# A change to a kernel

A Trainium2 kernel in Tile. Each change is traced through the code before it is run; then its result is given, and at the end why.

## The inputs

From the reference program:

~~~python
D_MODEL = 1024
BATCH = 1
SEQ = 1024
DEPTH = 1
CHUNK = 64
D_MIX = D_MODEL
HEAD_DIM = 64
N_HEADS_A = 8
N_HEADS_B = 8
D_A = N_HEADS_A * HEAD_DIM
D_B = N_HEADS_B * HEAD_DIM
SG_BLOCK = 128
Q_BLOCK = 128
D_FF = 2816
CONV_W = 3
EPS = 1e-6
D_IN = 2 * D_A + 3 * D_B + N_HEADS_B
DEPTH_2 = 2
GRID_W = 64
CTX_LEN = 256
A_HEADS = D_MODEL // (2 * HEAD_DIM)
A_WIDTH = A_HEADS * 2 * HEAD_DIM
A_IN_WIDTH = 4 * A_WIDTH
B_HEADS = D_MODEL // HEAD_DIM
B_KV_HEADS = 4
B_GROUP = B_HEADS // B_KV_HEADS
B_WIDTH = B_HEADS * HEAD_DIM
B_KV_WIDTH = B_KV_HEADS * HEAD_DIM
B_IN_WIDTH = 2 * B_WIDTH + 2 * B_KV_WIDTH
MIX_WIDTH = A_WIDTH
WINDOW = 128
BAND = Q_BLOCK + 2 * WINDOW
ROPE_THETA = 10000.0
NORM_EPS = 1e-6
SUBLN_EPS = 1e-5
NEG_INF = -1e30
ATTN_SCALE = HEAD_DIM ** -0.5
N_A_LAYERS = (DEPTH_2 + 1) // 2
N_B_LAYERS = DEPTH_2 // 2
_drawn_inputs = setup_inputs
def setup_inputs(seed=0):
    out = dict(first_inputs(seed))
    for name, value in second_inputs(seed + 1).items():
        if name != "x":
            out[name + "_2"] = value
    return out
def setup_inputs(seed=0):
    import zlib
    import numpy as np
    out = dict(_drawn_inputs(seed))
    spreads = {}
    factors = {'norm_mix_g': 3.295,
     'sg_ln_g': 7.86,
     'norm_ffn_g': 4.504,
     'b_conv': 4.303,
     'norm_final_g': 2.705,
     'b_mod_2': 4.468,
     'norm_g_2': 5.507,
     'a_lambda_q1_2': 7.545,
     'a_lambda_k1_2': 8.0,
     'a_subln_g_2': 7.719,
     'b_sink_2': 8.0,
     'final_g_2': 2.742}
    for name, (base, spread) in spreads.items():
        noise = np.random.default_rng([zlib.crc32(name.encode()), seed]).standard_normal(out[name].shape)
        drawn = base * np.exp(spread * noise) if base else spread * noise
        out[name] = __import__('jax').numpy.asarray(drawn.astype(out[name].dtype))
    for name, factor in factors.items():
        out[name] = (out[name] * factor).astype(out[name].dtype)
    return out
~~~

## The kernel

This version passes the check below. Parts that the changes do not touch are left out, as marked.

~~~python
from contextlib import ExitStack
import numpy as np
import concourse.bass as bass
import concourse.tile as tile
from concourse import mybir
F32 = mybir.dt.float32
F32R = mybir.dt.float32r
AF = mybir.ActivationFunctionType
ALU = mybir.AluOpType
AX = mybir.AxisListType
PSUM = bass.MemoryType.PSUM
DRAM = bass.MemoryType.DRAM
P = 128
T = 1024
D = 1024
KC = D // P
NB = T // P
CTX = 256
TT = CTX + T
# ... lines 20 to 22 left out
BIG_NEG = -3.0e38
# ... lines 24 to 26 left out
def body(tc, a, stop=None):
    nc = tc.nc
    top = ExitStack()
    with top:
        cp = top.enter_context(tc.tile_pool(name="const", bufs=1))
        ps = top.enter_context(tc.tile_pool(name="ps", bufs=1, space=PSUM))
        dr = top.enter_context(tc.tile_pool(name="dr", bufs=1, space=DRAM))
        prog = Prog(tc, nc, a, cp, ps, dr, stop)
        prog.run()
        prog.xpool.close()
        prog.wstack.close()
def weave(*lists):
    steps = sorted(((i + 0.5) / len(l), j, i) for j, l in enumerate(lists) for i in range(len(l)))
    for _, j, i in steps:
        lists[j][i]()
class Prog:
    def __init__(self, tc, nc, a, cp, ps, dr, stop):
        self.tc, self.nc, self.a, self.cp, self.ps, self.dr, self.stop = tc, nc, a, cp, ps, dr, stop
    def pool(self, name, bufs=1, side=None):
        return self.tc.tile_pool(name=name, bufs=bufs, side=side, reuse_waits="tile")
    def big(self):
        return self.ps.tile([P, 1024], F32, tag="big", name="big", bufs=2)
    def sm(self):
        return self.ps.tile([P, 512], F32, tag="sm", name="sm", bufs=3)
    def acc(self):
        return self.ps.tile([P, 512], F32, tag="acc", name="accp", bufs=1)
# ... lines 53 to 75 stand in the diff
            self.mods.append(self.cp.tile([P, 24, 2], F32, name=f"mod{l}"))
        self.bmod = [self.const(f"b_mod{l}", (P, 24)) for l in range(2)]
# ... lines 78 to 113 stand in the diff
            nc.scalar.copy(hi, tp)
            self.lo(nc.vector, lo, tp, hi)
            return
        t = pool.tile([P, 512], F32, tag="tt", name="tt", bufs=3)
        tv = t[:, 0:w]
        if len(tp.shape) == 3:
            tv = tv.rearrange("p (j q) -> p j q", j=tp.shape[1])
        nc.scalar.copy(tv, tp)
        if mode == 3:
            z = self.zero[:, 0:w]
            if len(tp.shape) == 3:
                z = z.rearrange("p (j q) -> p j q", j=tp.shape[1])
            nc.gpsimd.tensor_tensor(hi, tv, z, ALU.add)
# ... lines 127 to 138 stand in the diff
        out = self.sm()
        for t in range(n):
            self.nc.tensor.matmul(out[:, t:t + 1], acc[:, t * P:(t + 1) * P], self.ones[:, 0:1], start=True, stop=True)
        return out[:, 0:n]
    def rsqrt_tok(self, r, ms, div, eps):
        nc = self.nc
        nc.vector.tensor_scalar(r, ms, 1.0 / div, eps, op0=ALU.mult, op1=ALU.add)
        nc.scalar.activation(r, r, AF.Sqrt)
        nc.vector.reciprocal(r, r)
    def rows(self, pool, r, n):
        tp = self.sm()
        self.nc.tensor.transpose(tp[0:n, 0:P], r, self.ident)
        t = pool.tile([10, P], F32, tag="rows", name="rows", bufs=2)
# ... lines 152 to 156 left out
    def bcast(self, pool, out, r, n):
        t = self.rows(pool, r, n)
        for b0 in range(0, n, 4):
            b1 = min(b0 + 4, n)
            b = self.sm()
            self.spread(b, t, n, b0, b1)
            self.nc.scalar.copy(out[:, b0 * P:b1 * P], b[:, 0:(b1 - b0) * P])
    def dump(self, key):
        if self.stop == key:
            for k in range(KC):
                self.nc.sync.dma_start(self.a["out"][:, k, :], self.X[k])
# ... lines 168 to 177 left out
            return
        self.layer0()
        if self.dump("l0"):
            return
        self.layer1()
        if self.dump("l1"):
            return
        self.final()
    def mix(self):
        nc, a = self.nc, self.a
        self.xpool = ExitStack()
        qd = self.dr.tile([8, 2, 64, T], F32, name="qd")
# ... lines 190 to 201 stand in the diff
                    tp = self.sm()
                    for b in range(4):
                        nc.tensor.transpose(tp[:, b * P:(b + 1) * P], u[:, b0 + b, c * P:(c + 1) * P], self.ident)
# ... lines 205 to 214 stand in the diff
                    box["w"] = self.weights(a["w_out"][n][:, 0:4, :], [P, 4, P])
                wh, wl = box["w"]
                o = self.sm()
                sl = slice(h * 512, (h + 1) * 512)
                for i in range(4):
                    for j, (w, m) in enumerate(((wh, ca[i][0]), (wh, ca[i][1]), (wl, ca[i][0]))):
# ... lines 221 to 227 stand in the diff
                nc.scalar.copy(hi, ob[c])
                self.lo((nc.gpsimd, nc.vector)[c % 2], lo, ob[c], hi)
                cb.append((hi, lo))
            for n in range(KC):
                wh, wl = self.weights(a["w_out"][n][:, 4:8, :], [P, 4, P])
                o = self.big()
                self.gemm2(o, wh, wl, [x[0] for x in cb], [x[1] for x in cb])
                nc.vector.tensor_tensor(self.X[n], o, self.X[n], ALU.add)
    def gemm2(self, o, wh, wl, mh, ml):
        nc = self.nc
        n = len(mh)
        for i in range(n):
            for j, (w, m) in enumerate(((wh, mh[i]), (wh, ml[i]), (wl, mh[i]))):
                for h in (0, 512):
                    nc.tensor.matmul(o[:, h:h + 512], w[:, i, :], m[:, h:h + 512],
                                     start=(i == 0 and j == 0), stop=(i == n - 1 and j == 2))
    def mix_in(self, up, u, qd, kd, vd, cd):
        nc, a = self.nc, self.a
        with ExitStack() as st:
            hp = st.enter_context(self.pool("H"))
            hh = [hp.tile([P, T], F32R, name=f"hh{k}") for k in range(KC)]
            hl = [hp.tile([P, T], F32R, name=f"hl{k}") for k in range(KC)]
            rb = hp.tile([P, T], F32, name="rb")
# ... lines 251 to 277 stand in the diff
                fp = s2.enter_context(self.pool("fp"))
                lng = up.tile([P, 512], F32, name="lng")
                nc.gpsimd.dma_start(lng, a["ln_g"][0:1, :].broadcast_to([P, 512]))
                sgb = up.tile([P, 8], F32, name="sgb")
                nc.gpsimd.dma_start(sgb, a["sg_b"])
                sgh = up.tile([P, 8, P], F32R, name="sgh")
# ... lines 284 to 293 stand in the diff
                    v3 = vt.rearrange("p (h d) -> p h d", h=8)
                    nc.vector.reduce_sum(st_m[:, t, :], v3, axis=AX.X)
                    nc.vector.tensor_scalar(st_m[:, t, :], st_m[:, t, :], -1.0 / 64, None, op0=ALU.mult)
                    c3 = vc.rearrange("p (h d) -> p h d", h=8)
# ... lines 298 to 305 stand in the diff
                    nc.scalar.activation(vf, vf, AF.Sqrt)
                    nc.vector.reciprocal(vf, vf)
                    for t in range(t0, t0 + 4):
                        vc = vcs[t]
# ... lines 310 to 320 stand in the diff
                    v3 = vb.rearrange("p (h d) -> p h d", h=8)
# ... lines 322 to 344 stand in the diff
                    zh = fp.tile([P, T], F32R, tag="zh", name="zh", bufs=1)
                    zl = fp.tile([P, T], F32R, tag="zl", name="zl", bufs=1)
                    z = fp.tile([P, T], F32, tag="z", name="z", bufs=1)
                    nc.vector.tensor_tensor(z, o, rb, ALU.mult)
                    nc.scalar.copy(zh, z)
                    self.lo(nc.vector, zl, z, zh)
                    d = qd if n < 4 else kd
# ... lines 352 to 359 stand in the diff
        nc.gpsimd.dma_start(fb, self.a["f_b"])
        z = fp.tile([8, T], F32, tag="fz", name="fz")
        for h in (0, 1):
            sl = slice(h * 512, (h + 1) * 512)
            nc.scalar.copy(z[:, sl], o[h][32:40, :])
# ... lines 365 to 372 stand in the diff
        nc.vector.tensor_scalar(z, z, fb, 0.0, op0=ALU.add, op1=ALU.min)
        nc.vector.scalar_tensor_tensor(s, w, -1.0, s, op0=ALU.add, op1=ALU.add)
        nc.scalar.activation(c, w, AF.Ln)
        nc.vector.tensor_scalar(w, w, -1.0, 2.0, op0=ALU.mult, op1=ALU.add)
        nc.vector.tensor_tensor(s, s, w, ALU.mult)
        nc.vector.tensor_tensor(c, c, s, ALU.subtract)
        nc.vector.tensor_tensor(c, c, z, ALU.add)
        nc.vector.memset(w, 1.0)
# ... lines 381 to 395 stand in the diff
                v = sp.tile([P, NB, P], F32R, tag="v", name="v")
                bias = sp.tile([P, T], F32, tag="bias", name="bias")
                bd = sp.tile([P, NB, P], F32, tag="bd", name="bd", bufs=1)
                nc.sync.dma_start(q1.bitcast(F32), qd[h].rearrange("a d t -> (a d) t"))
                for x in (0, 64):
                    nc.sync.dma_start(k1[x:x + 64, :].bitcast(F32), kd[h, 0])
                    nc.sync.dma_start(k2[x:x + 64, :].bitcast(F32), kd[h, 1])
                nc.sync.dma_start(v.bitcast(F32), vd[h])
# ... lines 404 to 409 stand in the diff
    def fox_head(self, ap, head, state, obs):
        nc = self.nc
        h, q1, k1, k2, v, bias, bd = head
# ... lines 413 to 419 stand in the diff
                def one(j):
                    if j == 0:
                        box["o"] = self.acc()
                    o = box["o"]
                    x = P if j == nj - 1 else 0
                    for e in range(2):
                        nc.tensor.matmul(o[:, x:256], v[:, j, :], pt[j // 4][e][:, j % 4, x:256],
                                         start=(j == 0 and e == 0), stop=(j == nj - 1 and e == 1))
                def put():
                    o = box["o"]
                    t = ap.tile([64, 256], F32, tag="ot", name="ot")
                    nc.scalar.copy(t, o[64:128, 0:256])
                    r0 = 64 * (h % 2)
                    nc.vector.tensor_tensor(ob[r0:r0 + 64, i2 * 256:(i2 + 1) * 256], o[0:64, 0:256], t, ALU.add)
                return [lambda j=j: one(j) for j in range(nj)] + [put]
            for b in range(2):
                i = 2 * i2 + b
                p, steps = self.fox_rows(ap, i, q1, k1, k2, bias, bd)
                self.fox_slot(ap, state, steps)
                state["tr"] = [lambda j0=j0, p=p, i=i, b=b, pt=pt: self.fox_tr(ap, p, i, b, pt, j0) for j0 in range(0, i + 1, 4)]
                if b == 1:
                    state["next"] = av()
    def fox_slot(self, ap, state, steps):
        last = not steps
        av = state["av"]
# ... lines 445 to 451 stand in the diff
        if state["next"]:
            state["av"], state["next"] = state["next"], []
        if last:
            weave(state["av"])
    def fox_tr(self, ap, p, i, b, pt, j0):
        w = min(4, i + 1 - j0)
        tp = self.sm()
        for j in range(w):
            self.nc.tensor.transpose(tp[:, j * P:(j + 1) * P], p[:, (j0 + j) * P:(j0 + j + 1) * P], self.ident)
        t3 = tp[:, 0:w * P].rearrange("p (j q) -> p j q", j=w)
        dst = (slice(None), slice(0, w), slice(b * P, (b + 1) * P))
        self.split_t(ap, 0, t3, pt[j0 // 4][0][dst], pt[j0 // 4][1][dst], w * P)
    def fox_rows(self, ap, i, q1, k1, k2, bias, bd):
# ... lines 465 to 467 left out
        s = self.big()
# ... lines 469 to 476 left out
        def qk(c0, c1):
            for km, kk in enumerate((k1, k2)):
                nc.tensor.matmul(s[:, off + c0:off + c1], q1[:, i * P:(i + 1) * P], kk[:, c0:c1],
                                 start=(km == 0), stop=(km == 1))
        def soft():
            nc.vector.tensor_tensor_reduce(p[:, m:n], s[:, off + m:off + n], bd[:, i, :], op0=ALU.add, op1=ALU.max,
                                           scale=1.0, scalar=BIG_NEG, accum_out=mx[:, 0:1])
            if m:
                nc.vector.tensor_tensor_reduce(p[:, 0:m], s[:, off:off + m], bias[:, 0:m], op0=ALU.add, op1=ALU.max,
                                               scale=1.0, scalar=BIG_NEG, accum_out=mx[:, 1:2])
# ... lines 487 to 489 left out
            nc.scalar.activation(p[:, 0:n], p[:, 0:n], AF.Exp, bias=nb, scale=0.125, accum_out=r)
# ... lines 491 to 493 left out
        last = steps[-1]
        steps[-1] = lambda: (last(), soft())
        return p, steps
    def ffn(self):
        nc, a = self.nc, self.a
        with ExitStack() as st:
            hp = st.enter_context(self.pool("H2"))
            hh = [hp.tile([P, T], F32R, name=f"fh{k}") for k in range(KC)]
            hl = [hp.tile([P, T], F32R, name=f"fl{k}") for k in range(KC)]
            rb = hp.tile([P, T], F32, name="rb_ffn")
            g = self.cols["g_ffn"]
            with self.pool("sq2") as sq:
                acc = sq.tile([P, T], F32, name="acc2")
                for k in range(KC):
                    nc.scalar.activation(hh[k], self.X[k], AF.Identity, scale=g[:, k:k + 1])
                    nc.vector.scalar_tensor_tensor(hl[k], self.X[k], g[:, k:k + 1], hh[k].bitcast(F32),
                                                   op0=ALU.mult, op1=ALU.subtract)
                    self.sumsq(sq, acc, self.X[k], k, T)
                rt = sq.tile([P, NB], F32, name="rt_ffn")
                self.rsqrt_tok(rt, self.tok_sum(acc, NB), D, 1e-6)
                self.bcast(sq, rb, rt, NB)
            cw = hp.tile([P, 2 * FF_PAIRS, 4], F32, name="cw")
            nc.gpsimd.dma_start(cw, a["conv"])
            wp = st.enter_context(self.pool("wff"))
            yp = st.enter_context(self.pool("yff"))
            steps = self.mod_steps(0, yp)
            def up(n):
                wh, wl = self.weights(a["w_up"][n], [P, KC, P])
                o = self.big()
                self.gemm2(o, wh, wl, hh, hl)
                y = yp.tile([P, T], F32, tag="y", name="y", bufs=2)
                c = yp.tile([P, T], F32, tag="c", name="c", bufs=3)
                nc.vector.tensor_tensor(y, o, rb, ALU.mult)
                nc.scalar.activation(c, y, AF.Identity, scale=cw[:, n, 2:3], bias=cw[:, n, 3:4])
                nc.vector.scalar_tensor_tensor(c[:, 1:], y[:, :-1], cw[:, n, 1:2], c[:, 1:], op0=ALU.mult, op1=ALU.add)
                nc.vector.scalar_tensor_tensor(c[:, 2:], y[:, :-2], cw[:, n, 0:1], c[:, 2:], op0=ALU.mult, op1=ALU.add)
                return c
            def pair(i):
                cg = up(i)
                cv = up(FF_PAIRS + i)
                nc.scalar.activation(cg, cg, AF.Silu)
                nc.vector.tensor_tensor(cv, cg, cv, ALU.mult)
                gh = yp.tile([P, T], F32R, tag="gh", name="gh", bufs=4)
                gl = yp.tile([P, T], F32R, tag="gl", name="gl", bufs=4)
                nc.scalar.copy(gh, cv)
                self.lo(nc.vector, gl, cv, gh)
                return gh, gl
            def down(c0, gs):
                n_ = len(gs)
                for n in range(KC):
                    wh, wl = self.weights(a["w_down"][n][:, c0:c0 + n_, :], [P, n_, P], tag="d", pool=wp)
                    o = self.big()
                    self.gemm2(o, wh, wl, [x[0] for x in gs], [x[1] for x in gs])
                    nc.vector.tensor_tensor(self.X[n], o, self.X[n], ALU.add)
            c0, pend = 0, None
            for gsize in FF_GROUPS:
                gs = []
                for i in range(gsize):
                    gs.append(pair(c0 + i))
                    if c0 + i >= 1:
                        next(steps, None)
                    if i == 0 and pend:
                        down(*pend)
                pend = (c0, gs)
# ... lines 558 to 564 stand in the diff
            acc = [pool.tile([P, D], F32, tag=f"macc{v}", name=f"macc{v}", bufs=1) for v in range(2)]
            for k in range(KC):
                w = pool.tile([P, D], F32, tag="mw", name="mw", bufs=1)
                nc.sync.dma_start(w, self.a["w_mod"][l, k * P:(k + 1) * P, third * D:(third + 1) * D])
                for v in range(2):
                    s = self.cvec[:, v, k:k + 1]
                    if k == 0:
                        nc.vector.tensor_scalar(acc[v], w, s, None, op0=ALU.mult)
                    else:
                        nc.vector.scalar_tensor_tensor(acc[v], w, s, acc[v], op0=ALU.mult, op1=ALU.add)
                if k == KC - 1:
                    o = self.sm()
                    for v in range(2):
                        for n in range(KC):
                            nc.tensor.matmul(o[:, 2 * n + v:2 * n + v + 1], acc[v][:, n * P:(n + 1) * P],
                                             self.ones[:, 0:1], start=True, stop=True)
                    sl = slice(third * KC, (third + 1) * KC)
                    nc.vector.tensor_tensor(self.mods[l][:, sl, :], o[:, 0:16].rearrange("p (n v) -> p n v", v=2),
                                            self.bmod[l][:, sl].unsqueeze(2).broadcast_to([P, KC, 2]), ALU.add)
                yield
    def modulated(self, l, gkey, hh, hl, first):
        nc, a = self.nc, self.a
        mod = self.mods[l]
        with self.pool("mdn") as sq:
            gs = sq.tile([P, 2, KC], F32, name="gs")
            gx = sq.tile([P, KC], F32, name="gx")
            for v in range(2):
                nc.vector.scalar_tensor_tensor(gs[:, v, :], mod[:, KC:2 * KC, v], 1.0, self.cols[gkey],
                                               op0=ALU.add, op1=ALU.mult)
            accc = sq.tile([P, CTX], F32, name="accc")
            if first:
# ... lines 596 to 600 left out
            for k in range(KC):
                if k == 0:
                    nc.scalar.activation(accc, ct[k], AF.Square)
                else:
                    t = sq.tile([P, CTX], F32, tag="sqc", name="sqc", bufs=2)
                    nc.scalar.activation(t, ct[k], AF.Square)
                    nc.vector.tensor_tensor(accc, accc, t, ALU.add)
# ... lines 608 to 611 left out
            rb1 = sq.tile([P, T], F32, name="rb1") if first else None
            rb2 = sq.tile([P, T], F32, name="rb2")
            r2 = sq.tile([P, NB], F32, name="r2")
            if first:
                gf = self.cols["g_fin1"]
                nc.vector.tensor_tensor(gx, gs[:, 0, :], gf, ALU.mult)
                acc1 = sq.tile([P, T], F32, name="acc1")
                acc2 = sq.tile([P, T], F32, name="acc2")
                for k in range(KC):
                    self.sumsq(sq, acc1, self.X[k], k, T)
                    self.sumsq(sq, acc2, self.X[k], k, T, scale=gf[:, k:k + 1])
                r1 = sq.tile([P, NB], F32, name="r1")
                self.rsqrt_tok(r1, self.tok_sum(acc1, NB), D, 1e-6)
                nc.vector.tensor_tensor(r2, r1, r1, ALU.mult)
                nc.vector.tensor_tensor(r2, r2, self.tok_sum(acc2, NB), ALU.mult)
                self.rsqrt_tok(r2, r2, D, 1e-6)
                nc.vector.tensor_tensor(r2, r2, r1, ALU.mult)
            else:
                nc.vector.tensor_copy(gx, gs[:, 0, :])
                acc = sq.tile([P, T], F32, name="acc1")
                for k in range(KC):
                    self.sumsq(sq, acc, self.X[k], k, T)
                self.rsqrt_tok(r2, self.tok_sum(acc, NB), D, 1e-6)
            self.bcast(sq, rb2, r2, NB)
            for k in range(KC):
                for v, src, sc, r, sl, w in ((0, self.X[k], gx[:, k:k + 1], rb2, slice(CTX, TT), T),
                                             (1, ct[k], gs[:, 1, k:k + 1], rbc, slice(0, CTX), CTX)):
                    t = sq.tile([P, w], F32, tag=f"ht{v}", name=f"ht{v}", bufs=2)
                    nc.vector.scalar_tensor_tensor(t, src, sc, r, op0=ALU.mult, op1=ALU.mult)
                    nc.scalar.activation(hh[k][:, sl], t, AF.Identity, bias=mod[:, k, v:v + 1])
                    nc.vector.scalar_tensor_tensor(hl[k][:, sl], t, mod[:, k, v:v + 1], hh[k][:, sl].bitcast(F32),
# ... lines 643 to 648 left out
    def gemm_tt(self, wh, wl, hh, hl, ctx=True):
# ... lines 650 to 660 left out
    def rope_pair(self, pool, wsrc, hh, hl, dst, ctx, cs, sn):
        nc = self.nc
        off = CTX if ctx else 0
        zh, zl, m = [], [], []
        for x in range(2):
            zh.append(pool.tile([P, off + T], F32R, tag="zh", name="zh", bufs=2))
            zl.append(pool.tile([P, off + T], F32R, tag="zl", name="zl", bufs=2))
            wh, wl = self.weights(wsrc[x], [P, KC, P])
# ... lines 669 to 684 left out
    def layer0(self):
# ... lines 686 to 692 left out
        with self.pool("A0") as hp:
            hh = [hp.tile([P, TT], F32R, name=f"ah{k}") for k in range(KC)]
            hl = [hp.tile([P, TT], F32R, name=f"al{k}") for k in range(KC)]
            self.modulated(0, "g_n0", hh, hl, True)
            self.xpool.close()
            with ExitStack() as st:
# ... lines 699 to 718 left out
                for h in range(8):
                    wh, wl = self.weights(a["w_ag"][h], [P, KC, P])
                    o, c = self.gemm_tt(wh, wl, hh, hl)
                    g = zp.tile([P, TT], F32, tag="zh", name="g", bufs=2)
# ... lines 723 to 745 left out
        with ExitStack() as st:
            oh, ol = [], []
            for k in range(KC):
                tag, n = ("stk", 12) if k < 6 else ("p", 6)
                oh.append(ap.tile([P, TT], F32R, tag=tag, name="oh", bufs=n))
                ol.append(ap.tile([P, TT], F32R, tag=tag, name="ol", bufs=n))
# ... lines 752 to 755 left out
            gate = self.mods[0]
            for n in range(KC):
                wh, wl = self.weights(a["w_o"][0, n], [P, KC, P])
# ... lines 759 to 764 left out
    def alloc_x(self, load):
        self.xpool = ExitStack()
        xp = self.xpool.enter_context(self.pool("X2", 1, side="right"))
        self.X = [xp.tile([P, T], F32, name=f"Y{k}") for k in range(KC)]
        self.ctpool = ExitStack()
        cp = self.ctpool.enter_context(self.pool("CT", 1, side="right"))
# ... lines 771 to 774 left out
    def diff(self, sp, ap, o2, q2, k2, v2, g2, lam):
        nc = self.nc
        with ExitStack() as st:
# ... lines 778 to 783 left out
            tail, tr, av, nxt = None, [], [], []
            for h in range(8):
# ... lines 786 to 805 left out
                for qg in range(5):
# ... lines 807 to 809 left out
                    for b in range(2):
# ... lines 811 to 814 left out
                        tr = [lambda j0=j0, p=p, nj=nj, b=b, at=at: self.diff_tr(bp, p, nj, b, at, j0) for j0 in range(0, nj, 4)]
# ... lines 816 to 848 left out
    def diff_tail(self, ap, O, r1, sg, gsrc, dst):
# ... lines 850 to 852 left out
        sq = ap.tile([P, TT], F32, tag="dg", name="dsq", bufs=1)
# ... lines 854 to 862 left out
        for b0, b1 in ((0, 2), (2, 6), (6, 10)):
            o = self.sm()
            w = (b1 - b0) * P
            sl = slice(b0 * P, b1 * P)
# ... lines 867 to 870 left out
    def diff_rows(self, ap, i, n, maps, zero, lam, r1):
# ... lines 872 to 876 left out
        def qk(m, e):
            q, ka, kb = maps[m]
            c0, c1 = parts[e]
# ... lines 880 to 890 left out
            nc.vector.tensor_tensor_reduce(ps[m][:, c0:c1], s[:, off:off + w], zero[:, 0:w], op0=ALU.add, op1=ALU.max,
                                           scale=1.0, scalar=BIG_NEG, accum_out=mx[:, e:e + 1])
# ... lines 893 to 906 left out
    def layer1(self):
# ... lines 908 to 912 left out
        with self.pool("B0") as hp:
            hh = [hp.tile([P, TT], F32R, name=f"bh{k}") for k in range(KC)]
            hl = [hp.tile([P, TT], F32R, name=f"bl{k}") for k in range(KC)]
            self.modulated(1, "g_n1", hh, hl, False)
            with ExitStack() as st:
# ... lines 918 to 933 left out
                for h in range(8):
                    wh, wl = self.weights(a["w_bg"][h], [P, KC, P])
                    o, _ = self.gemm_tt(wh, wl, hh, hl, False)
# ... lines 937 to 947 left out
        with ExitStack() as st:
            cat = st.enter_context(self.pool("cat3"))
# ... lines 950 to 954 left out
            gate = self.mods[1]
            for n in range(KC):
                wh, wl = self.weights(a["w_o"][1, n], [P, KC, P])
# ... lines 958 to 963 left out
    def window(self, O, q3, k3, v3, g3):
        nc = self.nc
        with ExitStack() as st:
            sp = st.enter_context(self.pool("wstk"))
# ... lines 968 to 976 left out
            pend = []
# ... lines 978 to 996 left out
    def win_rows(self, ap, i, kv, qs, ka, kb, wm, wm0, sink, nsink):
        nc = self.nc
        hs = slice(4 * kv, 4 * kv + 4)
# ... lines 1000 to 1008 left out
        def qk(g):
# ... lines 1010 to 1016 left out
            nc.vector.tensor_tensor_reduce(p, s[:, 256:256 + n], mask, op0=ALU.add, op1=ALU.max,
                                           scale=1.0, scalar=BIG_NEG, accum_out=mx[:, g:g + 1])
# ... lines 1019 to 1030 left out
    def win_out(self, ap, i, kv, pl, jb, v, O, g3):
        nc = self.nc
        box = {}
        def tr(j):
# ... lines 1035 to 1037 left out
            hi = ap.tile([P, 512], F32R, tag="ph", name="ph", bufs=7)
            lo = ap.tile([P, 512], F32R, tag="pl", name="pl", bufs=7)
# ... lines 1040 to 1070 left out
    def final(self):
        nc = self.nc
        with self.pool("fin") as sq:
            acc = sq.tile([P, T], F32, name="accf")
# ... lines 1075 to 1163 left out
~~~

## The check

Each version is built for the chip and then run in the instruction-level simulator with its race detector on. The run must end, and the outputs must be finite and agree with the reference within bounds. A version can fail by a data race, a semaphore race, a deadlock, NaN or inf, wrong values, a read of memory that it has not written, or a refusal by the build. The simulator fills memory that was never written with NaN and refuses most reads of bytes that still belong to an earlier tile. Tile gives a tile its slot at its first write; tiles of one tag take their slots in the order in which the code first writes them, while other ready work may be reordered; a deadlock over slots is found when the kernel is built. The race detector takes semaphore waits and drains, with what follows from them, as order. Queue order serves between TensorE's matmuls and transposes, except in the row-tile case below; on another engine it does not order a compute instruction's write after an earlier compute instruction's read, whatever the distance. It also counts as data races, when nothing orders them, two engines on one PSUM bank and 32-partition quadrant, reads included; two matmuls from different row tiles of one tiling mode into one bank and quadrant; and two Pool instructions in which different Q7 cores both read or both write the same 16 partitions, the cores being counted from each operand's start partition. A wait on an engine's compute instruction covers its earlier compute instructions. Most reads of SBUF or PSUM bytes last written under another tensor's name are refused, padding included.

## Change 1, to the kernel above

~~~diff
--- before.py
+++ after.py
@@ -53,23 +53,24 @@
     def open_w(self):
         self.wstack = ExitStack()
         self.wpool = self.wstack.enter_context(self.pool("W"))
-    def const(self, key, shape, dtype=F32):
+    def const(self, key, shape, dtype=F32, eng=None):
         t = self.cp.tile(list(shape), dtype, name="c_" + key)
-        self.nc.sync.dma_start(t, self.a[key])
+        (eng or self.nc.sync).dma_start(t, self.a[key])
         return t
     def lo(self, eng, out, src, hi):
         eng.tensor_tensor(out, src, hi.bitcast(F32), ALU.subtract)
     def setup(self):
         nc = self.nc
-        self.ident = self.const("ident", (P, P))
+        self.cols = {}
+        self.cols["g_mix"] = self.const("g_mix", (P, KC), eng=nc.sync)
         self.ones = self.cp.tile([P, P], F32, name="ones")
         nc.vector.memset(self.ones, 1.0)
-        self.ones_r = self.cp.tile([P, P], F32R, name="ones_r")
-        nc.vector.tensor_copy(self.ones_r, self.ones)
+    def setup2(self):
+        nc = self.nc
+        self.ident = self.const("ident", (P, P))
         self.erow = self.cp.tile([10, 10, P], F32, name="erow")
         nc.vector.tensor_copy(self.erow, self.ident[0:10, 0:10].unsqueeze(2).broadcast_to([10, 10, P]))
-        self.cols = {}
-        for key in ("g_mix", "g_ffn", "g_fin1", "g_n0", "g_n1", "g_fin2"):
+        for key in ("g_ffn", "g_fin1", "g_n0", "g_n1", "g_fin2"):
             self.cols[key] = self.const(key, (P, KC))
         self.mods = []
         for l in range(2):
@@ -78,36 +79,44 @@
         self.cvec = self.cp.tile([P, 2, KC], F32, name="cvec")
         nc.sync.dma_start(self.cvec, self.a["cvec"])
         nc.scalar.activation(self.cvec, self.cvec, AF.Silu)
-    def weights(self, src, shape, tag="w", raw_bufs=2, bufs=2, pool=None, q=None):
+    def weights(self, src, shape, tag="w", raw_bufs=2, bufs=2, pool=None, tags=None):
         nc = self.nc
         pool = pool or self.wpool
-        raw = pool.tile(shape, F32, tag=tag + "r", name=tag + "r", bufs=raw_bufs)
-        (q or nc.sync).dma_start(raw, src)
-        hi = pool.tile(shape, F32R, tag=tag + "h", name=tag + "h", bufs=bufs)
-        lo = pool.tile(shape, F32R, tag=tag + "l", name=tag + "l", bufs=bufs)
+        tr, th, tl = tags or (tag + "r", tag + "h", tag + "l")
+        raw = pool.tile(shape, F32, tag=tr, name="wr", bufs=raw_bufs)
+        nc.sync.dma_start(raw, src)
+        hi = pool.tile(shape, F32R, tag=th, name="wh", bufs=bufs)
+        lo = pool.tile(shape, F32R, tag=tl, name="wl", bufs=bufs)
         nc.scalar.copy(hi, raw)
         self.lo(nc.gpsimd, lo, raw, hi)
         return hi, lo
-    def gemm_tok(self, hh, hl, src, nt, width, evac):
-        nc = self.nc
+    def tok_banks(self, t0, n, width):
+        ts = list(range(t0, t0 + n))
+        if t0 % 8 == 0:
+            bg = [self.big() for _ in range((n + 1) // 2)]
+            outs = [bg[i // 2][:, 512 * (i % 2):512 * (i % 2) + width] for i in range(n)]
+        else:
+            outs = [(self.sm() if i < 3 else self.acc())[:, 0:width] for i in range(n)]
+        return ts, outs
+    def tok_step(self, bank, w, hh, hl, kk):
+        wh, wl = w
+        for t, o in zip(*bank):
+            sl = slice(t * P, (t + 1) * P)
+            for e in range(2):
+                k = 2 * kk + e
+                self.nc.tensor.matmul(o, hh[k][:, sl], wh[:, e, :], start=(k == 0), stop=False)
+                self.nc.tensor.matmul(o, hh[k][:, sl], wl[:, e, :], start=False, stop=False)
+                self.nc.tensor.matmul(o, hl[k][:, sl], wh[:, e, :], start=False, stop=(k == KC - 1))
+    def gemm_tok(self, hh, hl, src, nt, width, evac, first=None):
         for t0 in range(0, nt, 4):
-            ts = list(range(t0, min(t0 + 4, nt)))
-            if t0 % 8 == 0:
-                bg = [self.big() for _ in range((len(ts) + 1) // 2)]
-                outs = [bg[i // 2][:, 512 * (i % 2):512 * (i % 2) + width] for i in range(len(ts))]
+            if t0 or first is None:
+                bank = self.tok_banks(t0, min(4, nt - t0), width)
+                for kk in range(KC // 2):
+                    self.tok_step(bank, self.weights(src(kk), [P, 2, width]), hh, hl, kk)
             else:
-                outs = [(self.sm() if i < 3 else self.acc())[:, 0:width] for i in range(len(ts))]
-            for kk in range(KC // 2):
-                wh, wl = self.weights(src(kk), [P, 2, width])
-                for i, t in enumerate(ts):
-                    sl = slice(t * P, (t + 1) * P)
-                    for e in range(2):
-                        k = 2 * kk + e
-                        nc.tensor.matmul(outs[i], hh[k][:, sl], wh[:, e, :], start=(k == 0), stop=False)
-                        nc.tensor.matmul(outs[i], hh[k][:, sl], wl[:, e, :], start=False, stop=False)
-                        nc.tensor.matmul(outs[i], hl[k][:, sl], wh[:, e, :], start=False, stop=(k == KC - 1))
-            for i, t in enumerate(ts):
-                evac(t, outs[i])
+                bank = first
+            for t, o in zip(*bank):
+                evac(t, o)
     def split_t(self, pool, mode, tp, hi, lo, w):
         nc = self.nc
         if mode == 0:
@@ -127,12 +136,12 @@
         else:
             nc.scalar.copy(hi, tv)
         self.lo(nc.gpsimd, lo, tv, hi)
-    def sumsq(self, pool, acc, chunk, k, w, scale=None):
+    def sumsq(self, pool, acc, chunk, k, w, scale=None, tag="sq"):
         nc = self.nc
         if k == 0:
             self.nc.scalar.activation(acc, chunk, AF.Square, **({} if scale is None else {"scale": scale}))
             return
-        sq = pool.tile([P, w], F32, tag="sq", name="sq", bufs=2)
+        sq = pool.tile([P, w], F32, tag=tag, name="sq", bufs=2)
         nc.scalar.activation(sq, chunk, AF.Square, **({} if scale is None else {"scale": scale}))
         nc.vector.tensor_tensor(acc, acc, sq, ALU.add)
     def tok_sum(self, acc, n):
@@ -190,12 +199,16 @@
         kd = self.dr.tile([8, 2, 64, T], F32, name="kd")
         vd = self.dr.tile([8, P, NB, P], F32, name="vd")
         cd = self.dr.tile([8, T], F32, name="cd")
+        fsa = ExitStack()
+        fa = fsa.enter_context(self.pool("fstk0"))
         uvp = ExitStack()
-        up = uvp.enter_context(self.pool("uv", 1, side="right"))
+        up = uvp.enter_context(self.pool("uv"))
         u = up.tile([P, NB, 512], F32, name="u")
         self.mix_in(up, u, qd, kd, vd, cd)
         with ExitStack() as st:
-            cat = st.enter_context(self.pool("cat"))
+            xp = self.xpool.enter_context(self.pool("X", 1, side="right"))
+            self.X = [xp.tile([P, T], F32, name=f"X{k}") for k in range(KC)]
+            cat = st.enter_context(self.pool("cat", 1, side="right"))
             ca = [[cat.tile([P, T], F32R, tag=f"ca{e}", name=f"ca{e}", bufs=4) for e in range(2)] for _ in range(4)]
             for c in range(4):
                 for b0 in (0, 4):
@@ -205,10 +218,6 @@
                     sl = slice(b0 * P, b0 * P + 512)
                     self.split_t(None, 0, tp, ca[c][0][:, sl], ca[c][1][:, sl], 512)
             uvp.close()
-            xp = self.xpool.enter_context(self.pool("X", 1, side="right"))
-            self.X = [xp.tile([P, T], F32, name=f"X{k}") for k in range(KC)]
-            for k in range(KC):
-                nc.sync.dma_start(self.X[k], a["xT"][:, k, :])
             ob = [cat.tile([P, T], F32, name=f"ob{c}") for c in range(4)]
             def part(n, h, box={}):
                 if h == 0:
@@ -221,7 +230,8 @@
                         nc.tensor.matmul(o, w[:, i, :], m[:, sl], start=(i == 0 and j == 0), stop=(i == 3 and j == 2))
                 nc.vector.tensor_tensor(self.X[n][:, sl], o, self.X[n][:, sl], ALU.add)
             fill = [lambda n=n, h=h: part(n, h) for n in range(KC) for h in range(2)]
-            self.fox(ob, fill, qd, kd, vd, cd)
+            self.fox(fa, ob, fill, qd, kd, vd, cd)
+            fsa.close()
             cb = []
             for c in range(4):
                 hi, lo = [cat.tile([P, T], F32R, tag=f"ca{e}", name=f"cb{e}", bufs=4) for e in range(2)]
@@ -251,27 +261,46 @@
             rt = hp.tile([P, NB], F32, name="rt")
             wf = hp.tile([P, KC, P], F32R, name="wf")
             g = self.cols["g_mix"]
-            fo = [self.sm() for _ in range(2)]
+            bank0 = self.tok_banks(0, 4, 512)
             with self.pool("sqp") as sq:
-                xs = [sq.tile([P, T], F32, tag="x", name="x", bufs=8) for _ in range(KC)]
+                xs = [sq.tile([P, T], F32, tag="x", name="x", bufs=6) for _ in range(KC)]
+                acc = sq.tile([P, T], F32, name="acc")
+                ws = {}
+                def load_w(kk):
+                    ws[kk] = self.weights(a["w_uv"][2, kk], [P, 2, 512])
+                def conv(k):
+                    nc.scalar.activation(hh[k], xs[k], AF.Identity, scale=g[:, k:k + 1])
+                    nc.vector.scalar_tensor_tensor(hl[k], xs[k], g[:, k:k + 1], hh[k].bitcast(F32),
+                                                   op0=ALU.mult, op1=ALU.subtract)
+                nc.sync.dma_start(xs[0], a["xT"][:, 0, :])
+                load_w(0)
+                nc.sync.dma_start(xs[1], a["xT"][:, 1, :])
+                conv(0)
+                conv(1)
+                for kk in range(KC // 2):
+                    if kk:
+                        load_w(kk)
+                    for k in (2 * kk + 2, 2 * kk + 3):
+                        if k < KC:
+                            nc.sync.dma_start(xs[k], a["xT"][:, k, :])
+                            conv(k)
+                    if kk == 0:
+                        wfr = sq.tile([P, KC, 8], F32, name="wfr")
+                        nc.sync.dma_start(wfr, a["w_f"])
+                        nc.gpsimd.memset(wf.bitcast(F32), 0.0)
+                        nc.gpsimd.tensor_copy(wf[:, :, 0:8], wfr)
+                        self.lo(nc.gpsimd, wf[:, :, 32:40], wfr, wf[:, :, 0:8])
+                    for k in (2 * kk, 2 * kk + 1):
+                        self.sumsq(sq, acc, xs[k], k, T)
+                    self.tok_step(bank0, ws[kk], hh, hl, kk)
+                    if kk == 0:
+                        self.setup2()
+                fo = [self.sm() for _ in range(2)]
                 for k in range(KC):
-                    nc.sync.dma_start(xs[k], a["xT"][:, k, :])
-                wfr = sq.tile([P, KC, 8], F32, name="wfr")
-                nc.gpsimd.dma_start(wfr, a["w_f"])
-                nc.gpsimd.memset(wf.bitcast(F32), 0.0)
-                nc.gpsimd.tensor_copy(wf[:, :, 0:8], wfr)
-                self.lo(nc.gpsimd, wf[:, :, 32:40], wfr, wf[:, :, 0:8])
-                acc = sq.tile([P, T], F32, name="acc")
-                for k in range(KC):
-                    x = xs[k]
-                    nc.scalar.activation(hh[k], x, AF.Identity, scale=g[:, k:k + 1])
-                    nc.vector.scalar_tensor_tensor(hl[k], x, g[:, k:k + 1], hh[k].bitcast(F32),
-                                                   op0=ALU.mult, op1=ALU.subtract)
                     for j, m in enumerate((hh[k], hl[k])):
                         for h in (0, 1):
                             nc.tensor.matmul(fo[h], wf[:, k, :], m[:, h * 512:(h + 1) * 512],
                                              start=(k == 0 and j == 0), stop=(k == KC - 1 and j == 1))
-                    self.sumsq(sq, acc, x, k, T)
                 self.rsqrt_tok(rt, self.tok_sum(acc, NB), D, 1e-6)
                 self.bcast(sq, rb, rt, NB)
             with ExitStack() as s2:
@@ -284,10 +313,14 @@
                 sgl = up.tile([P, 8, P], F32R, name="sgl")
                 st_m = up.tile([P, NB, 8], F32, name="st_m")
                 st_v = up.tile([P, NB, 8], F32, name="st_v")
-                vnh = up.tile([P, NB, 512], F32R, name="vnh")
-                vnl = up.tile([P, NB, 512], F32R, name="vnl")
+                vnh = up.tile([P, 4, 512], F32R, name="vnh")
+                vnl = up.tile([P, 4, 512], F32R, name="vnl")
                 vcs = {}
+                def put_u(t, o):
+                    nc.scalar.activation(u[:, t, :], o, AF.Gelu, scale=rt[:, t:t + 1])
                 def put_v(t, o):
+                    if t == 4:
+                        ln_v(0)
                     vt = fp.tile([P, 512], F32, tag="vb", name="vt", bufs=2)
                     vc = vcs[t] = fp.tile([P, 512], F32, tag="vc", name="vc", bufs=4)
                     nc.scalar.activation(vt, o, AF.Gelu, scale=rt[:, t:t + 1])
@@ -298,8 +331,6 @@
                     nc.vector.tensor_tensor(c3, v3, st_m[:, t, :].unsqueeze(2).broadcast_to([P, 8, 64]), ALU.add)
                     nc.scalar.activation(vt, vc, AF.Square)
                     nc.vector.reduce_sum(st_v[:, t, :], v3, axis=AX.X)
-                    if t % 4 == 3:
-                        ln_v(t - 3)
                 def ln_v(t0):
                     vf = st_v[:, t0:t0 + 4, :].rearrange("p a b -> p (a b)")
                     nc.vector.tensor_scalar(vf, vf, 1.0 / 64, 1e-6, op0=ALU.mult, op1=ALU.add)
@@ -310,11 +341,20 @@
                         c3 = vc.rearrange("p (h d) -> p h d", h=8)
                         nc.vector.tensor_tensor(c3, c3, st_v[:, t, :].unsqueeze(2).broadcast_to([P, 8, 64]), ALU.mult)
                         nc.gpsimd.tensor_tensor(vc, vc, lng, ALU.mult)
-                        nc.scalar.copy(vnh[:, t, :], vc)
-                        self.lo(nc.vector, vnl[:, t, :], vc, vnh[:, t, :])
-                def put_u(t, o):
-                    nc.scalar.activation(u[:, t, :], o, AF.Gelu, scale=rt[:, t:t + 1])
+                        nc.scalar.copy(vnh[:, t - t0, :], vc)
+                        self.lo(nc.vector, vnl[:, t - t0, :], vc, vnh[:, t - t0, :])
+                    for h in range(8):
+                        hs = slice(h * 64, (h + 1) * 64)
+                        o = self.sm()[:, 0:256]
+                        nc.tensor.matmul(o, sgh[:, h, :], vnh[:, :, hs], start=True, stop=False)
+                        nc.tensor.matmul(o, sgh[:, h, :], vnl[:, :, hs], start=False, stop=False)
+                        nc.tensor.matmul(o, sgl[:, h, :], vnh[:, :, hs], start=False, stop=True)
+                        uh = u[:, t0:t0 + 4, hs]
+                        nc.vector.scalar_tensor_tensor(uh, o.rearrange("p (b d) -> p b d", b=4), sgb[:, h:h + 1], uh,
+                                                       op0=ALU.add, op1=ALU.mult)
                 def put_vb(t, o):
+                    if t == 0:
+                        ln_v(4)
                     vb = fp.tile([P, 512], F32, tag="vb", name="vb", bufs=2)
                     nc.scalar.activation(vb, o, AF.Identity, scale=rt[:, t:t + 1])
                     vhl = fp.tile([P, 8, P], F32R, tag="vhl", name="vhl", bufs=1)
@@ -322,23 +362,16 @@
                     nc.scalar.copy(vhl[:, :, 0:64], v3)
                     self.lo(nc.vector, vhl[:, :, 64:128], v3, vhl[:, :, 0:64])
                     nc.sync.dma_start(vd[:, :, t, :].rearrange("h p e -> p h e"), vhl.bitcast(F32))
-                def gate(h):
-                    hs = slice(h * 64, (h + 1) * 64)
-                    o = self.sm()
-                    nc.tensor.matmul(o, sgh[:, h, :], vnh[:, :, hs], start=True, stop=False)
-                    nc.tensor.matmul(o, sgh[:, h, :], vnl[:, :, hs], start=False, stop=False)
-                    nc.tensor.matmul(o, sgl[:, h, :], vnh[:, :, hs], start=False, stop=True)
-                    nc.vector.scalar_tensor_tensor(u[:, :, hs], o.rearrange("p (b d) -> p b d", b=NB), sgb[:, h:h + 1],
-                                                   u[:, :, hs], op0=ALU.add, op1=ALU.mult)
-                self.gemm_tok(hh, hl, lambda kk: a["w_uv"][1, kk], NB, 512, put_v)
+                self.gemm_tok(hh, hl, lambda kk: a["w_uv"][2, kk], NB, 512, put_u, bank0)
                 self.forget(fp, fo, rb, cd)
-                self.gemm_tok(hh, hl, lambda kk: a["w_uv"][2, kk], NB, 512, put_u)
                 sgr = fp.tile([P, 8, P], F32, tag="fz", name="sgr")
                 nc.gpsimd.dma_start(sgr, a["sg_wT"])
                 nc.gpsimd.memset(sgr[64:128, :, 0:64], 0.0)
                 nc.scalar.copy(sgh, sgr)
                 self.lo(nc.gpsimd, sgl, sgr, sgh)
-                for n in range(KC):
+                self.gemm_tok(hh, hl, lambda kk: a["w_uv"][1, kk], NB, 512, put_v)
+                self.gemm_tok(hh, hl, lambda kk: a["w_uv"][0, kk], NB, 512, put_vb)
+                for n in (0, 4, 1, 5, 2, 6, 3, 7):
                     wh, wl = self.weights(a["w_qk"][n], [P, KC, P])
                     o = self.big()
                     self.gemm2(o, wh, wl, hh, hl)
@@ -352,8 +385,6 @@
                     c = 2 * (n % 4)
                     nc.sync.dma_start(d[c:c + 2, 0], zh.bitcast(F32))
                     nc.sync.dma_start(d[c:c + 2, 1], zl.bitcast(F32))
-                    gate(n)
-                self.gemm_tok(hh, hl, lambda kk: a["w_uv"][0, kk], NB, 512, put_vb)
     def forget(self, fp, o, rb, cd):
         nc = self.nc
         fb = fp.tile([8, 1], F32, name="fb")
@@ -365,8 +396,8 @@
             nc.vector.tensor_tensor(z[:, sl], o[h][0:8, :], z[:, sl], ALU.add)
         nc.vector.tensor_tensor(z, z, rb[0:8, :], ALU.mult)
         s = fp.tile([8, T], F32, tag="z", name="fs")
-        w = fp.tile([8, T], F32, name="fw")
-        c = fp.tile([8, T], F32, name="fc")
+        w = fp.tile([8, T], F32, tag="zh", name="fw")
+        c = fp.tile([8, T], F32, tag="zl", name="fc")
         nc.scalar.activation(s, z, AF.Abs, bias=fb)
         nc.scalar.activation(s, s, AF.Sigmoid, scale=-1.0)
         nc.vector.tensor_scalar(w, s, -1.0, 1.0, op0=ALU.mult, op1=ALU.add)
@@ -381,15 +412,16 @@
         nc.vector.tensor_tensor_scan(s, w, c, 0.0, op0=ALU.mult, op1=ALU.add)
         nc.vector.tensor_scalar(s, s, -8.0, None, op0=ALU.mult)
         nc.sync.dma_start(cd, s)
-    def fox(self, obs, fill, qd, kd, vd, cd):
+    def fox(self, fa, obs, fill, qd, kd, vd, cd):
         nc = self.nc
         with ExitStack() as st:
-            sp = st.enter_context(self.pool("fstk", bufs=2))
+            fb = st.enter_context(self.pool("fstk1"))
             ap = st.enter_context(self.pool("fatt", bufs=2))
             mask = ap.tile([P, P], F32, name="cmask", bufs=1)
             nc.gpsimd.dma_start(mask, self.a["cmask"])
             heads, state = [], {"tr": [], "av": [], "next": [], "fill": fill, "n": 0}
             for h in range(8):
+                sp = (fa, fb)[h % 2]
                 q1 = sp.tile([P, T], F32R, tag="q1", name="q1")
                 k1 = sp.tile([P, T], F32R, tag="k1", name="k1")
                 k2 = sp.tile([P, T], F32R, tag="k2", name="k2")
@@ -404,6 +436,9 @@
                 nc.sync.dma_start(bias, cd[h:h + 1, :].broadcast_to([P, T]))
                 nc.gpsimd.tensor_tensor(bd, bias.rearrange("p (b s) -> p b s", b=NB),
                                         mask.unsqueeze(1).broadcast_to([P, NB, P]), ALU.add)
+                if h == 1:
+                    for k in range(KC):
+                        nc.sync.dma_start(self.X[k], self.a["xT"][:, k, :])
                 heads.append((h, q1, k1, k2, v, bias, bd))
                 self.fox_head(ap, heads[-1], state, obs)
             self.fox_slot(ap, state, [])
@@ -413,7 +448,7 @@
         ob = obs[h // 2]
         for i2 in range(NB // 2):
             nj = 2 * i2 + 2
-            pt = [[ap.tile([P, 4, 2 * P], F32R, tag=f"pt{e}", name=f"pt{e}", bufs=4) for e in range(2)]
+            pt = [[ap.tile([P, 4, 2 * P], F32R, tag=f"pt{e}", name=f"pt{e}", bufs=3) for e in range(2)]
                   for _ in range((nj + 3) // 4)]
             def av(nj=nj, pt=pt, i2=i2):
                 box = {}
@@ -445,7 +480,7 @@
         state["av"] = []
         state["n"] += 1
         fill = []
-        if state["fill"] and (state["n"] % 3 == 2 or last):
+        if state["fill"] and (state["n"] % 3 == 2 and state["n"] > 9 or last):
             fill = [state["fill"].pop(0)] if not last else state["fill"]
         weave(steps, state["tr"], av, fill)
         state["tr"] = []
@@ -558,7 +593,29 @@
                 c0 += gsize
             for _ in steps:
                 pass
-            down(*pend)
+            c0, gs = pend
+            ws = []
+            for n0 in (0, 4):
+                ws.append(self.weights(a["w_down"][n0:n0 + 4, :, c0:c0 + 2, :].rearrange("n p c m -> p n c m"), [P, 4, 2, P]))
+            accs = [yp.tile([P, T], F32, tag="c", name=f"acc{v}", bufs=3) for v in range(2)]
+            gf = self.cols["g_fin1"]
+            for h in range(2):
+                sl = slice(h * 512, (h + 1) * 512)
+                for n in range(KC):
+                    wh, wl = [w[:, n % 4] for w in ws[n // 4]]
+                    if n % 2 == 0:
+                        big = self.big()
+                    o = big[:, 512 * (n % 2):512 * (n % 2) + 512]
+                    for i, (gh, gl) in enumerate(gs):
+                        for j, (w, m) in enumerate(((wh, gh), (wh, gl), (wl, gh))):
+                            nc.tensor.matmul(o, w[:, i, :], m[:, sl], start=(i == 0 and j == 0),
+                                             stop=(i == len(gs) - 1 and j == 2))
+                    x = self.X[n][:, sl]
+                    nc.vector.tensor_tensor(x, o, x, ALU.add)
+                    for v in range(2):
+                        self.sumsq(yp, accs[v][:, sl], x, n, 512, scale=gf[:, n:n + 1] if v else None, tag="y")
+                if h == 0:
+                    self.accs = accs
     def mod_steps(self, l, pool):
         nc = self.nc
         for third in range(3):
~~~

### Trace

1. The hunks in order.
   - `const` gains `eng`. `setup` keeps only `g_mix` and `ones`; `setup2` takes ident, erow, cols, mods, cvec; `ones_r` goes.
   - `weights` loses `q`, gains `tags`.
   - `gemm_tok` is split into `tok_banks`/`tok_step` with a `first` bank; `sumsq` gains `tag`.
   - `mix`: new left pool `fstk0`; `uv` moves left; X is opened earlier and `cat` goes right; the X load moves into `fox`.
   - `mix_in`: `xs` bufs 8→6, the first u bank is interleaved, `fo` comes later, `vnh`/`vnl` are halved, gating moves into `ln_v`, the gemm order changes.
   - `forget`: `fw`, `fc` use tags `zh`, `zl`.
   - `fox`: two stack pools, `pt` bufs 4→3, fill delayed past n=9.
   - `ffn`: the last `down` is written out with half-width groups and `accs`.

2. Is anything from `setup2` read before it is written? `conv` reads `self.cols["g_mix"]`, written in `setup`. `tok_step` reads only hh, hl and weights. `setup2()` is called at kk=0. The first ident use is `rows` through `bcast`, and the first `erow` use is in the spread, both after the kk loop. `tok_sum` uses `self.ones`, memset in `setup`. No printed line reads `ones_r` or passes `q=`; hidden lines cannot be judged.

3. `xs` ring of 6. Tiles 0 to 5 take the slots. At kk=2, `xs[6]` and `xs[7]` are written; `xs[0]` and `xs[1]` were last read by `sumsq` at kk=0. At kk=3 no k<8 remains to load. `conv(6)`, `conv(7)` at kk=2 precede `tok_step(…,3)`. Weights: kk=0 is loaded before the loop, kk=1 to 3 at the top of each trip. Matmul flags: start at k=0 (kk=0, e=0), stop at k=7. Each out is a separate 2 KiB bank of the two bigs, so no `first_mm` clears another group.

4. SBUF bytes per partition at the `sqp` phase.
   - const: 512+512+5120+192+384+192+64 = 6976.
   - W: six slots of 4096 = 24576.
   - fstk0: q1, k1, k2, v, bias, bd = 24576.
   - uv: 16384+2048+32+8192+512+16384 = 43552.
   - H: 65536+4096+32+4096 = 73760.
   - sqp: 24576+4096+8192+1024+256 = 38144.
   - Sum 211584, against about 208 KiB on the Trainium skill's SBUF page. The old version: 7488+24576+59936+73760+46336 = 212096. The new sum is smaller, so any hidden const that fitted before fits now.
   - The `fp` phase is 4096+8192+4096+4096+12288+32 = 32800, below sqp.
   - Fox phase: stacks go from 45056 to 49152, `pt` from 32768 to 24576; a net fall.

5. Pool nesting. Left: W, fstk0, uv, then H and its children, closed in `mix_in`. `uvp.close()` pops uv. `fstk1` and `fatt` open over fstk0 and close inside `fox`; then `fsa.close()`. Right: X, then cat; cat closes first. With uv still open: 6976+24576+24576+43552+32768+49152 = 181600, which fits.

6. PSUM: big uses 4 banks, sm 3, acc 1. `fo` holds two sm slots while `gemm_tok(… put_u, bank0)` at t0=4 wants three more, and `forget` comes after it. Can it block for ever? The matmul for t=5 waits for a `fo` slot. `forget` reads `fo`, `rb` and fresh fp tags, none produced by the t0=4 bank, so its `nc.scalar.copy` and the `nc.vector.tensor_tensor` that reads `o[h][0:8, :]` are ready work, and once both have read them the slots are released. bank0's bigs are evacuated by `put_u`, which needs only `rt`. `tok_sum`, `rows` and the spreads cycle through the third sm slot one after another before this.

7. `ln_v(0)` sits in `put_v` at t=4, before `nc.scalar.activation(vt, o, …)`. The outs of t=4,5,6 hold all sm slots, and `ln_v` asks for `self.sm()`. Does the reader of out 4 depend on `ln_v`'s matmuls? It writes `vt`, tag `vb` with 2 slots; vt(2) was released after its `reduce_sum`. It needs `rt` and the finished matmul. Neither waits on `ln_v`, so the activation can run ahead and free sm, as for `forget`. vc(4) needs the slot of vc(0), released after the `lo` into `vnl`, which needs no PSUM. No cycle. `ln_v(4)` at put_vb t=0 is issued while that bank is in bigs; sm is free once the earlier readers end.

8. Gate arithmetic. vnh `[P,4,512]` at index t−t0 gives rhs `[P,4,64]`, 256 columns; out is `sm[:,0:256]`, and `b=4` matches `u[:, t0:t0+4, hs]`. u is fully evacuated earlier in program. `sgh`, `sgl` are written before the v gemm. The second `ln_v` rewrites vnh after the first's matmuls; same tile, so Tile adds the waits. Blocks are independent, so each token block receives its gate once, at t0=0 and t0=4.

9. `forget` tags: `fw` on zh, `fc` on zl, `fs` on z, all first written before the q/k loop, whose tiles wait for them. The order (0,4,1,5,…) keeps `n < 4` and `n % 4`, so each qd/kd row pair is written once.

10. X load: heads give 8 slots each, so n=8 after head 0. The load is emitted at h=1 before n=9. Fill needs n>9 and n%3==2: 11, 14, …, 62, 18 chances for 16 steps; `last` drains the remainder. No part reads an unloaded X.

11. `pt` with 3 slots: i2=2 has C, D and i2=3 has E, F. In the weave of i=7, tr steps sit at 0.25 and 0.75, av's seven at 0.07, 0.21, 0.36, 0.5, …. C's last read (j=3) is at 0.5, before F's write at 0.75. Other transitions need at most 3. The two head pools alternate, and head h's deferred av ends within head h+1 before h+2 loads.

12. `ffn` tail: `[P,4,2,P]` is 4096 bytes, the size of tag w, and two sets fill bufs=2. The slice `c0:c0+2` asks for a last group of two; `FF_GROUPS` is left out. Each n uses its own bank of a big. Every X[n] half gets its add once. `accs` use two of three `c` slots, and their squares use `y`; sumsq writes at n=0 first. Printed `modulated` still computes its own sums, so they change no output.

13. Nothing followed to a failure. The riskiest new access is the sm tile in `ln_v(0)`, closed by `nc.scalar.activation(vt, o, AF.Gelu, …)` depending on nothing that `ln_v`'s matmuls produce. The remainder of the risk is the hidden `FF_GROUPS` and callers. A pass is the forecast.

Verdict before the run: it passes the check (chance of passing: 77 in 100).

### Result

The version passed the check.

## Why change 1 passed

A near version read memory that it had not written, or went out of bounds:

~~~text
RuntimeError: Attempt to read data for sbuf tensor X0_1780 (id: 224) accessed memory that's potentially conflicting with
  - zh_1767 (line 378, 
~~~

From that version to this one:

~~~diff
--- before.py
+++ after.py
@@ -481,5 +481,5 @@
         state["n"] += 1
         fill = []
-        if state["fill"] and (state["n"] % 3 == 2 and state["n"] > 6 or last):
+        if state["fill"] and (state["n"] % 3 == 2 and state["n"] > 9 or last):
             fill = [state["fill"].pop(0)] if not last else state["fill"]
         weave(steps, state["tr"], av, fill)
~~~

The change could most easily have broken at the late load of X. `nc.sync.dma_start(self.X[k], self.a["xT"][:, k, :])` now stands under `if h == 1:`, while the fill steps `part(n, h)` read `self.X[n][:, sl]` and add to it. Each head calls `fox_slot` once per row, eight times, so `state["n"]` runs 1 to 8 in head 0. The load is written before head 1's first slot, n=9. The guard `state["n"] % 3 == 2 and state["n"] > 9` lets the first fill out at n=11, after the load.

In the near version `> 6` also admits n=8, because 8 % 3 = 2. That slot pops `part(0, 0)`, which reads X0 before any DMA into it has been traced. The bytes were last written as `zh` in the projection phase, whose pools are closed. The message, as far as it is printed, names X0 and zh. The guard is the only difference between the two versions.

The rule comes from the code and the check: Tile orders a read only after writes that the code places before it, and the simulator refuses most reads of bytes that still belong to an earlier tile. The slots over `ln_v`, `fo` and `pt` also held in the run.

On a chip. No chip run of this version is shown, and a pass in the simulator leaves that open.

The trace in hindsight. The forecast was right. Step 10 closed the place that the near version broke: n=8 ends head 0, the load comes before n=9, and the first fill is 11; its 18 chances for 16 steps recount correctly. Step 13 named the sm tile in `ln_v(0)` as the riskiest access, whereas the near run points to the X load against the fill guard. Step 2 is false in "The first ident use is `rows` through `bcast`": `setup2` itself reads `self.ident[0:10, 0:10]` for `erow`, just after its load. The sums in steps 4 and 5 recount to 211584 and 181600. Steps 2 and 12 rested partly on left-out lines (callers, the spread, `FF_GROUPS`); the pass settles those doubts, and the slot doubts of steps 6, 7 and 11.

To carry over. When a load is moved into a loop while deferred steps that use its tile are released by a counter guard, compute the counter's value at the load and the first value that the guard admits. The first release must come after the load in the code.
